# Split weight slots and small address gaps in the SBUF layout of the dense phases

A Trainium2 kernel in raw Bass, reviewed for correctness before it was run.

## The reference

~~~python
import math
import jax
import jax.numpy as jnp
from jax import lax
import numpy as np
D_MODEL = 1024
BATCH = 1
SEQ = 256
DEPTH = 2
N_A_LAYERS = DEPTH // 2
N_B_LAYERS = DEPTH - N_A_LAYERS
N_DENSE_LAYERS = (DEPTH + 1) // 2
N_MOE_LAYERS = DEPTH // 2
HGRN_EXPAND = 128
HGRN_HEADS = D_MODEL // HGRN_EXPAND
HGRN_DK = HGRN_EXPAND
HGRN_DV = D_MODEL // HGRN_HEADS
HGRN_CHUNK = 64
SWA_HEAD_DIM = 64
SWA_Q_HEADS = D_MODEL // SWA_HEAD_DIM
SWA_KV_HEADS = 4
SWA_GROUP = SWA_Q_HEADS // SWA_KV_HEADS
WINDOW = 128
REL_BUCKETS = 32
REL_MAX_DIST = 128
D_FF_DENSE = 2816
N_EXPERTS = 8
TOP_K = 2
D_FF_EXPERT = 3584
MOE_BLOCK = 256
NORM_EPS = 1e-6
kernel_name = 'hybrid_hgrn2_swa_yoco_moe'
def rmsnorm(x, gain):
    xf = x.astype(jnp.float32)
    y = xf * lax.rsqrt(jnp.mean(xf * xf, axis=-1, keepdims=True) + NORM_EPS)
    return (y * gain.astype(jnp.float32)).astype(x.dtype)
def hgrn2_mixer(hn, w_in, lb, g_norm, w_out):
    B, S, _ = hn.shape
    nc = S // HGRN_CHUNK
    proj = hn @ w_in
    q, f_raw, i_in, o_gate = jnp.split(proj, 4, axis=-1)
    lbf = lb.astype(jnp.float32)
    f = lbf + (1.0 - lbf) * jax.nn.sigmoid(f_raw.astype(jnp.float32))
    log_f = jnp.log(f)
    k = 1.0 - f
    def to_chunks(t, d):
        return t.astype(jnp.float32).reshape(B, nc, HGRN_CHUNK, HGRN_HEADS, d).transpose(1, 0, 3, 2, 4)
    qc = to_chunks(q, HGRN_DK)
    kc = to_chunks(k, HGRN_DK)
    vc = to_chunks(i_in, HGRN_DV)
    gc = to_chunks(log_f, HGRN_DK)
    causal = jnp.tril(jnp.ones((HGRN_CHUNK, HGRN_CHUNK), dtype=bool))
    def chunk_step(state, inp):
        qt, kt, vt, gt = inp
        b = jnp.cumsum(gt, axis=2)
        rel = b[:, :, :, None, :] - b[:, :, None, :, :]
        decay = jnp.exp(jnp.where(causal[:, :, None], rel, -jnp.inf))
        scores = jnp.einsum('bhtd,bhsd,bhtsd->bhts', qt, kt, decay)
        o = scores @ vt + jnp.einsum('bhtd,bhde->bhte', qt * jnp.exp(b), state)
        b_last = b[:, :, -1:, :]
        new_state = jnp.exp(b_last[:, :, 0, :])[..., None] * state + jnp.einsum(
            'bhsd,bhse->bhde', kt * jnp.exp(b_last - b), vt)
        return new_state, o
    s0 = jnp.zeros((B, HGRN_HEADS, HGRN_DK, HGRN_DV), jnp.float32)
    _, o = lax.scan(chunk_step, s0, (qc, kc, vc, gc))
    o = o.transpose(1, 0, 3, 2, 4).reshape(B, S, HGRN_HEADS, HGRN_DV)
    o = rmsnorm(o, g_norm).reshape(B, S, HGRN_HEADS * HGRN_DV)
    o = o * jax.nn.silu(o_gate.astype(jnp.float32))
    return o.astype(hn.dtype) @ w_out
def shared_kv(h, kv_norm, kv_w, k_gain):
    B, S, _ = h.shape
    nb = S // WINDOW
    hn = rmsnorm(h, kv_norm)
    kv = hn @ kv_w
    k, v = jnp.split(kv, 2, axis=-1)
    k = rmsnorm(k.reshape(B, S, SWA_KV_HEADS, SWA_HEAD_DIM), k_gain)
    v = v.reshape(B, S, SWA_KV_HEADS, SWA_HEAD_DIM)
    def band(t):
        tp = jnp.pad(t.astype(jnp.float32), ((0, 0), (WINDOW, 0), (0, 0), (0, 0)))
        tb = tp.reshape(B, nb + 1, WINDOW, SWA_KV_HEADS, SWA_HEAD_DIM)
        return jnp.concatenate([tb[:, :-1], tb[:, 1:]], axis=2)
    return band(k), band(v)
def rel_bucket(n):
    max_exact = REL_BUCKETS // 2
    nf = jnp.maximum(n, 1).astype(jnp.float32)
    large = max_exact + (jnp.log(nf / max_exact) / math.log(REL_MAX_DIST / max_exact)
                         * (REL_BUCKETS - max_exact)).astype(jnp.int32)
    large = jnp.minimum(large, REL_BUCKETS - 1)
    return jnp.where(n < max_exact, n, large)
def swa_attention(hn, k_band, v_band, w_q, q_gain, sink, rel_bias, w_o):
    B, S, _ = hn.shape
    nb = S // WINDOW
    q = (hn @ w_q).reshape(B, S, SWA_Q_HEADS, SWA_HEAD_DIM)
    q = rmsnorm(q, q_gain)
    qb = q.astype(jnp.float32).reshape(B, nb, WINDOW, SWA_KV_HEADS, SWA_GROUP, SWA_HEAD_DIM)
    scores = jnp.einsum('bnqkgd,bnskd->bnkgqs', qb, k_band) * (SWA_HEAD_DIM ** -0.5)
    qi = jnp.arange(WINDOW)[:, None]
    kj = jnp.arange(2 * WINDOW)[None, :]
    dist = qi + WINDOW - kj
    in_win = (dist >= 0) & (dist < WINDOW)
    bias = rel_bias.astype(jnp.float32)[rel_bucket(jnp.maximum(dist, 0))]
    bias = bias.transpose(2, 0, 1).reshape(SWA_KV_HEADS, SWA_GROUP, WINDOW, 2 * WINDOW)
    first_ok = (jnp.arange(nb)[:, None] > 0) | (jnp.arange(2 * WINDOW)[None, :] >= WINDOW)
    valid = in_win[None, :, :] & first_ok[:, None, :]
    logits = jnp.where(valid[None, :, None, None], scores + bias, -jnp.inf)
    sink_l = sink.astype(jnp.float32).reshape(SWA_KV_HEADS, SWA_GROUP)[None, None, :, :, None, None]
    m = jnp.maximum(jnp.max(logits, axis=-1, keepdims=True), sink_l)
    p = jnp.exp(logits - m)
    probs = p / (jnp.sum(p, axis=-1, keepdims=True) + jnp.exp(sink_l - m))
    out = jnp.einsum('bnkgqs,bnskd->bnqkgd', probs, v_band).reshape(B, S, SWA_Q_HEADS * SWA_HEAD_DIM)
    return out.astype(hn.dtype) @ w_o
def swiglu(hn, w_gate, w_up, w_down):
    return (jax.nn.silu(hn @ w_gate) * (hn @ w_up)) @ w_down
def moe_swiglu(hn, w_router, w_gate, w_up, w_down):
    B, S, D = hn.shape
    T = B * S
    A = T * TOP_K
    xt = hn.reshape(T, D)
    logits = (xt @ w_router).astype(jnp.float32)
    top_logit, top_idx = lax.top_k(logits, TOP_K)
    gates = jax.nn.softmax(top_logit, axis=-1)
    flat_e = top_idx.reshape(A)
    flat_tok = jnp.repeat(jnp.arange(T, dtype=jnp.int32), TOP_K)
    flat_g = gates.reshape(A)
    order = jnp.argsort(flat_e, stable=True)
    s_e = flat_e[order]
    s_tok = flat_tok[order]
    s_g = flat_g[order]
    counts = jnp.bincount(flat_e, length=N_EXPERTS)
    padded = (counts + MOE_BLOCK - 1) // MOE_BLOCK * MOE_BLOCK
    pad_end = jnp.cumsum(padded)
    pad_start = pad_end - padded
    grp_start = jnp.cumsum(counts) - counts
    dest = pad_start[s_e] + jnp.arange(A) - grp_start[s_e]
    m_pad = A + N_EXPERTS * MOE_BLOCK
    n_blk = m_pad // MOE_BLOCK
    row_tok = jnp.zeros((m_pad,), jnp.int32).at[dest].set(s_tok)
    row_g = jnp.zeros((m_pad,), jnp.float32).at[dest].set(s_g)
    blk_e = jnp.minimum(jnp.searchsorted(pad_end, jnp.arange(n_blk) * MOE_BLOCK, side='right'),
                        N_EXPERTS - 1)
    xs = xt[row_tok].reshape(n_blk, MOE_BLOCK, D)
    def expert_block(args):
        xb, e = args
        hid = jax.nn.silu(xb @ w_gate[e]) * (xb @ w_up[e])
        return hid @ w_down[e]
    yb = lax.map(expert_block, (xs, blk_e)).reshape(m_pad, D)
    y = jnp.zeros((T, D), hn.dtype).at[row_tok].add(
        (yb.astype(jnp.float32) * row_g[:, None]).astype(hn.dtype))
    return y.reshape(B, S, D)
def setup_inputs(seed: int = 0) -> dict:
    key = jax.random.key(seed)
    ks = jax.random.split(key, 24)
    D = D_MODEL
    f32 = jnp.float32
    def w(k, shape, fan_in):
        return jax.random.normal(k, shape, f32) * (fan_in ** -0.5)
    def gain(k, shape):
        return 1.0 + 0.05 * jax.random.normal(k, shape, f32)
    q_width = SWA_Q_HEADS * SWA_HEAD_DIM
    kv_width = 2 * SWA_KV_HEADS * SWA_HEAD_DIM
    return {
        'x': jax.random.normal(ks[0], (BATCH, SEQ, D), f32),
        'hgrn_w_in': w(ks[1], (N_A_LAYERS, D, 4 * D), D),
        'hgrn_lb': 0.1 * jax.random.normal(ks[2], (DEPTH + 1, D), f32),
        'hgrn_gnorm': gain(ks[3], (N_A_LAYERS, HGRN_DV)),
        'hgrn_w_out': w(ks[4], (N_A_LAYERS, D, D), D),
        'swa_w_q': w(ks[5], (N_B_LAYERS, D, q_width), D),
        'swa_q_gain': gain(ks[6], (N_B_LAYERS, SWA_HEAD_DIM)),
        'swa_sink': jax.random.normal(ks[7], (N_B_LAYERS, SWA_Q_HEADS), f32),
        'swa_w_o': w(ks[8], (N_B_LAYERS, q_width, D), q_width),
        'kv_norm': gain(ks[9], (D,)),
        'kv_w': w(ks[10], (D, kv_width), D),
        'k_gain': gain(ks[11], (SWA_HEAD_DIM,)),
        'rel_bias': 0.5 * jax.random.normal(ks[12], (REL_BUCKETS, SWA_Q_HEADS), f32),
        'attn_norm': gain(ks[13], (DEPTH, D)),
        'ffn_norm': gain(ks[14], (DEPTH, D)),
        'ffn_w_gate': w(ks[15], (N_DENSE_LAYERS, D, D_FF_DENSE), D),
        'ffn_w_up': w(ks[16], (N_DENSE_LAYERS, D, D_FF_DENSE), D),
        'ffn_w_down': w(ks[17], (N_DENSE_LAYERS, D_FF_DENSE, D), D_FF_DENSE),
        'moe_router': w(ks[18], (N_MOE_LAYERS, D, N_EXPERTS), D),
        'moe_w_gate': w(ks[19], (N_MOE_LAYERS, N_EXPERTS, D, D_FF_EXPERT), D),
        'moe_w_up': w(ks[20], (N_MOE_LAYERS, N_EXPERTS, D, D_FF_EXPERT), D),
        'moe_w_down': w(ks[21], (N_MOE_LAYERS, N_EXPERTS, D_FF_EXPERT, D), D_FF_EXPERT),
    }
def reference(x, hgrn_w_in, hgrn_lb, hgrn_gnorm, hgrn_w_out, swa_w_q, swa_q_gain, swa_sink,
              swa_w_o, kv_norm, kv_w, k_gain, rel_bias, attn_norm, ffn_norm, ffn_w_gate,
              ffn_w_up, ffn_w_down, moe_router, moe_w_gate, moe_w_up, moe_w_down):
    h = x
    lb_all = jnp.cumsum(jax.nn.softmax(hgrn_lb.astype(jnp.float32), axis=0), axis=0)
    k_band = None
    v_band = None
    for l in range(DEPTH):
        hn = rmsnorm(h, attn_norm[l])
        if l < N_A_LAYERS:
            a = l
            h = h + hgrn2_mixer(hn, hgrn_w_in[a], lb_all[l], hgrn_gnorm[a], hgrn_w_out[a])
        else:
            bi = l - N_A_LAYERS
            h = h + swa_attention(hn, k_band, v_band, swa_w_q[bi], swa_q_gain[bi], swa_sink[bi],
                                  rel_bias, swa_w_o[bi])
        hn = rmsnorm(h, ffn_norm[l])
        if l % 2 == 0:
            h = h + swiglu(hn, ffn_w_gate[l // 2], ffn_w_up[l // 2], ffn_w_down[l // 2])
        else:
            h = h + moe_swiglu(hn, moe_router[l // 2], moe_w_gate[l // 2], moe_w_up[l // 2],
                               moe_w_down[l // 2])
        if l == N_A_LAYERS - 1:
            k_band, v_band = shared_kv(h, kv_norm, kv_w, k_gain)
    return h
_drawn_inputs = setup_inputs
def setup_inputs(seed=0):
    import zlib
    import numpy as np
    out = dict(_drawn_inputs(seed))
    spreads = {}
    factors = {}
    for name, (base, spread) in spreads.items():
        noise = np.random.default_rng([zlib.crc32(name.encode()), seed]).standard_normal(out[name].shape)
        drawn = base * np.exp(spread * noise) if base else spread * noise
        out[name] = jnp.asarray(drawn.astype(out[name].dtype))
    for name, factor in factors.items():
        out[name] = (out[name] * factor).astype(out[name].dtype)
    return out
~~~

## The kernel before

This version passed the check below.

Parts that the change does not touch are left out, as marked.

~~~python
import math
import itertools
from contextlib import ExitStack
import numpy as np
import concourse.bass as bass
from concourse import mybir
P = 128
D = 1024
KT = D // P
T = 256
TT = T // P
HEADS, HD = 8, 128
CH = 64
NCH = T // CH
QH, KVH, AD = 16, 4, 64
GRP = QH // KVH
WIN = 128
BUCKETS, MAX_DIST = 32, 128
FF = 2816
E, FE = 8, 3584
FKT = FE // P
LOOP_SLOT = 128
EPS = 1e-6
MASKED = -1e30
CW = 2048
RAW, SPLIT = 6, 3
LEAD = 2
N_IN, N_OUT, N_FF, N_DOWN, N_K, N_Q, N_V, N_O = 16, 4, 2 * FF // 256, FF // 256, 1, 4, 1, 4
C_OUT = N_IN
C_FF = C_OUT + N_OUT
C_DOWN = C_FF + N_FF
C_KV = C_DOWN + N_DOWN
C_Q = C_KV + N_K
C_V = C_Q + N_Q
C_O = C_V + N_V
C_MOE = C_O + N_O
CAP, GRPS, GTOK = 96, 3, 32
SUPERS = ((0, 384), (1536, 512))
N_UP, N_DN = 4 * KT, FE // 256
N_LOADS = N_UP + N_DN
LOAD_SIZES = [4 * SUPERS[i // (2 * KT)][1] for i in range(N_UP)] + [2 * D] * N_DN
LOAD_ENDS = list(itertools.accumulate(LOAD_SIZES))
RING = LOAD_ENDS[-1] // 3
SIGNALS = N_LOADS // 2
def ring_offset(k):
    return (LOAD_ENDS[k] - LOAD_SIZES[k]) % RING
def overwritten(k):
    last = LOAD_ENDS[k] - 1 - RING
    if last < 0:
        last += LOAD_ENDS[-1]
        return next(m for m in range(N_LOADS) if LOAD_ENDS[m] > last) - N_LOADS
    return next(m for m in range(N_LOADS) if LOAD_ENDS[m] > last)
MAX_ITEMS = 13
ROWS = 1408
ZERO_ROW = ROWS - 1
K_ID, K_ANTI, K_TRI, K_STRICT, K_IOTA, K_HOT, K_MASK, K_END = 0, 128, 256, 640, 768, 896, 1280, 1664
K_ZERO, K_ALL = K_END, K_END + D
def shape_constants():
# ... lines 59 to 69 left out
    for m in range(3 * P):
# ... lines 71 to 77 left out
        else:
            c[:, K_MASK + m] = MASKED
    return c
def build_program(nc, a, out):
    f32, f32r = mybir.dt.float32, mybir.dt.float32r
    i32, u32 = mybir.dt.int32, mybir.dt.uint32
    ALU, ACT, AX = mybir.AluOpType, mybir.ActivationFunctionType, mybir.AxisListType
    MUL, ADD, SUB = ALU.mult, ALU.add, ALU.subtract
    def plain(ap):
        return ap.bitcast(f32)
    w_in = a["hgrn_w_in"][0]
    deep = lambda w, c, n: w[:, c:c + n].rearrange("(k p) c -> p k c", p=P)
    flat = lambda w, r, n: w[r:r + n, :].rearrange("(k p) c -> p k c", p=P)
    stream = []
    for part in (1, 0, 2, 3):
# ... lines 93 to 103 left out
    def up_source(e, i):
        sup, half, kt = i // (2 * KT), i // KT % 2, i % KT
        at, n = SUPERS[sup]
        w = a["moe_w_up"] if half else a["moe_w_gate"]
        return w[0][bass.ds(e, 1), P * kt:P * kt + P, at:at + 4 * n].rearrange("e p c -> p (e c)")
    def down_source(e, i):
        r = 256 * i
        return a["moe_w_down"][0][bass.ds(e, 1), r:r + 256, :].rearrange("e (p k) c -> p (e k) c", k=2)
    scratch = nc.dram_tensor("bias_rows", [QH, 3 * P], f32, kind="Internal").ap()
    slot_rows = nc.dram_tensor("slot_rows", [ROWS, D], f32, kind="Internal").ap()
    x_rows = slot_rows.rearrange("r (q d) -> (r q) d", q=4)
    ctx = ExitStack()
    with ctx:
        def sb(stack, name, shape, dt=f32):
            return stack.enter_context(nc.sbuf_tensor(name, shape, dt))
        def sem(name):
            return ctx.enter_context(nc.semaphore(name))
        raw = sb(ctx, "raw", [P, RAW, CW])
        h = sb(ctx, "h", [P, TT, D])
        with ExitStack() as over:
            early = sb(over, "early", [P, TT, 2, D])
        ht_hi = sb(ctx, "ht_hi", [P, KT, T], f32r)
        ht_lo = sb(ctx, "ht_lo", [P, KT, T], f32r)
        xs = sb(ctx, "xs", [P, TT, D])
        const = sb(ctx, "const", [P, K_END])
        vecs = sb(ctx, "vecs", [48, P])
        cols = sb(ctx, "cols", [P, 64])
        gain_row = sb(ctx, "gain_row", [P, D])
        gnorm = sb(ctx, "gnorm", [P, HD])
        qgain = sb(ctx, "qgain", [P, AD])
        kgain = sb(ctx, "kgain", [P, AD])
        sink = sb(ctx, "sink", [P, QH])
        rel = sb(ctx, "rel", [BUCKETS, QH])
        router = sb(ctx, "router", [P, KT, E])
        bias_row = sb(ctx, "bias_row", [QH, 3 * P])
        tok_sum = sb(ctx, "tok_sum", [P, 4, TT])
        tok_rstd = sb(ctx, "tok_rstd", [P, 4, TT])
        rstd_row = sb(ctx, "rstd_row", [P, T])
        eps = sb(ctx, "eps", [P, 1])
        warm = sb(ctx, "warm", [P, 1])
        minus_half = sb(ctx, "minus_half", [P, TT])
        ssq = sb(ctx, "ssq", [P, 32])
        rstd = sb(ctx, "rstd", [P, 32])
        lb = sb(ctx, "lb", [P, 8, 8])
        items = sb(ctx, "items", [1, 32], i32)
        end_base = sb(ctx, "end_base", [P, 1])
        end_pos = sb(ctx, "end_pos", [P, TT, 2])
        in_end = sb(ctx, "in_end", [P, TT, 2])
        away = sb(ctx, "away", [P, TT, 2])
        early_slot = sb(ctx, "early_slot", [P, TT, 2], u32)
        dense = ExitStack()
        w_hi = sb(dense, "w_hi", [P, SPLIT, CW], f32r)
        w_lo = sb(dense, "w_lo", [P, SPLIT, CW], f32r)
        s = ExitStack()
        fT = sb(s, "fT", [P, HEADS, T])
        qT = sb(s, "qT", [P, HEADS, T])
        gT = sb(s, "gT", [P, HEADS, T])
        eT = sb(s, "eT", [P, HEADS, T])
        q_from = [sb(s, f"q_from{j}", [P, HEADS, NCH - 1 - j, CH]) for j in range(NCH - 1)]
        val = sb(s, "val", [P, TT, D])
        og = sb(s, "og", [P, TT, D])
        sc = sb(s, "sc", [P, 2, 3 * P])
        mid = sb(s, "mid", [P, HEADS, NCH])
        tot = sb(s, "tot", [P, HEADS, NCH])
        dec = sb(s, "dec", [P, 6, HEADS])
        s.close()
        s = ExitStack()
        mid_hi = sb(s, "mid_hi", [P, FF // P, T], f32r)
        mid_lo = sb(s, "mid_lo", [P, FF // P, T], f32r)
        ff_silu = sb(s, "ff_silu", [P, 2, 512])
        ff_hid = sb(s, "ff_hid", [P, 2, 512])
        s.close()
        s = ExitStack()
        bias_rev = sb(s, "bias_rev", [P, QH, 2 * P])
        vt = sb(s, "vt", [P, TT, 256])
        kT = sb(s, "kT", [P, KVH, T])
        aqT = sb(s, "aqT", [P, QH // 2, T])
        prs = [sb(s, "pr0", [P, 12, P])]
        pTs = [sb(s, "pT0", [P, 12, P])]
        kvs = ExitStack()
        kv_hi = sb(kvs, "kv_hi", [P, KT, T], f32r)
        kv_lo = sb(kvs, "kv_lo", [P, KT, T], f32r)
        kvs.close()
        pairs = ExitStack()
        prs.append(sb(pairs, "pr1", [P, 12, P]))
        pTs.append(sb(pairs, "pT1", [P, 12, P]))
        pairs.close()
        over_kv = sb(s, "over_kv", [P, 2 * KT * T])
# ... lines 192 to 198 left out
        s.close()
        dense.close()
        more_ring = sb(ctx, "more_ring", [P, RING - RAW * CW])
        xT = sb(ctx, "xT", [P, GRPS, KT, GTOK])
        sel = sb(ctx, "sel", [P, TT, CAP])
        xr = sb(ctx, "xr", [P, GRPS, D // 4])
        slot = sb(ctx, "slot", [P, TT, 2, 4], u32)
        steps = sb(ctx, "steps", [P, 44])
        quarters = sb(ctx, "quarters", [P, 4])
# ... lines 208 to 216 left out
        e_hid = sb(s, "e_hid", [P, GRPS, 512])
        hidT = [sb(s, f"hidT{i}", [P, GRPS, n // GTOK, GTOK]) for i, (at, n) in enumerate(SUPERS)]
        s.close()
        hnT = sb(ctx, "hnT", [P, KT, T])
# ... lines 221 to 238 left out
        banks = [ctx.enter_context(nc.psum_tensor(f"bank{i}", [P, 512], f32)) for i in range(8)]
        turn = banks[6:8]
        raw_full = [sem(f"raw_full{i}") for i in range(RAW)]
        hi_ready = sem("hi_ready")
        split_ready = sem("split_ready")
        chunk_used = sem("chunk_used")
        tile_done = sem("tile_done")
# ... lines 246 to 277 left out
        first_full = sem("first_full")
        first_hi = sem("first_hi")
        first_lo = sem("first_lo")
        keys_ready = sem("keys_ready")
        q_normed = sem("q_normed")
# ... lines 283 to 334 left out
        spread = [[sem(f"spread{t}{i}") for i in range(2)] for t in range(TT)]
        xr_loaded = sem("xr_loaded")
        y_stored = sem("y_stored")
        fetched = [[sem(f"fetched{t}{i}") for i in range(2)] for t in range(TT)]
        early_ready = sem("early_ready")
        early_added = sem("early_added")
        end_turned = sem("end_turned")
        end_sel_ready = sem("end_sel_ready")
        end_full = sem("end_full")
        combined = sem("combined")
        stored = sem("stored")
        sp_pace = sem("sp_pace")
        pool_pace = sem("pool_pace")
        act_pace = sem("act_pace")
        block = ctx.enter_context(nc.Block())
        def proj_bank(c):
            return banks[c % 4] if c < 12 else banks[4 + c % 2]
        def split_view(buf, c, width):
            return buf[:, c % SPLIT, :].rearrange("p (k c) -> p k c", c=width)
        def ring_place(k):
            at, size, first = ring_offset(k), LOAD_SIZES[k], (RAW - C_MOE % RAW) * CW
            flat = raw[:, :, :].rearrange("p r c -> p (r c)")
            if at < first:
                assert at + size <= first
                at += C_MOE % RAW * CW
            elif at < RAW * CW:
                assert at + size <= RAW * CW
                at -= first
            else:
                flat, at = more_ring, at - RAW * CW
            return flat[:, at:at + size]
        LOGIT_BANKS = ([banks[2], banks[3], banks[0]], [banks[4], banks[5], banks[1]])
        PAIR_BANKS = [banks[0], banks[1], banks[4], banks[5]]
        HGRN_OUT = [[banks[2], banks[3]], [banks[0], banks[1]]]
        OUT_BANKS = [[banks[2], banks[3]], [banks[0], banks[4]]]
        TURN_ATT = 3 + HEADS + 4 + TT + 4 + 4 * KVH
        GROUPS = ((0, 0), (0, 1), (1, 0), (1, 1))
        FRESH_1 = [banks[4], banks[5], banks[2], banks[3]]
        FRESH_2 = {(0, 0): banks[6], (0, 1): banks[7], (1, 0): banks[4], (1, 1): banks[5]}
        LO_FFN, LO_KV, LO_Q = 4, 8, 12
        END_BANKS = [banks[1], banks[2], banks[5], banks[0]]
        TURN0 = TURN_ATT
        H_MOE = 8
        RAW_TURN = {(0, 0): banks[1], (0, 1): banks[5], (1, 0): banks[6], (1, 1): banks[7]}
        LOGITS = [banks[2][:, 0:E], banks[1][:, 0:E]]
        RANKS = [banks[0][:, 0:E], banks[6][:, 0:E]]
        COUNTS = banks[2][:, 2 * E:3 * E]
        def normal_rows(t, c):
            quarter = lambda row: row.rearrange("p (m c i) -> p m c i", c=4, i=GTOK)[:, :, c, :]
            return nc.vector.scalar_tensor_tensor(out=xs[:, t, 256 * c:256 * c + 256].rearrange("p (m i) -> p m i", i=GTOK),
                                               in0=quarter(h[:, t, :]), scalar=tok_rstd[:, 3, t:t + 1],
                                               in1=quarter(gain_row[:, :]), op0=MUL, op1=MUL)
        @block.sync
        def _(sp):
# ... lines 389 to 398 left out
            ]
            for c, src in enumerate(stream):
                if c == 4:
                    for param, values in loads:
# ... lines 403 to 405 left out
                if c >= RAW:
                    sp.wait_ge(split_ready, c - RAW + 1)
                dst = raw[:, c % RAW, :].rearrange("p (k c) -> p k c", k=src.shape[1])
                if c == 0:
                    sp.dma_start(dst[:, 0:4, :], src[:, 0:4, :]).then_inc(first_full, 16)
# ... lines 411 to 419 left out
            def wait_used(n, k):
# ... lines 421 to 427 left out
                sp.sem_inc(sp_pace, 1)
            in_raw = sum(end <= RAW * CW for end in LOAD_ENDS)
            first_lap = sum(end <= RING for end in LOAD_ENDS)
            for k in range(in_raw):
                sp.wait_ge(split_ready, C_MOE - RAW + (LOAD_ENDS[k] - 1) // CW + 1)
                load(0, k)
            sp.wait_ge(chunk_used, C_MOE)
# ... lines 435 to 468 left out
        def _(pool):
# ... lines 470 to 490 left out
            for t in range(TT):
                if t == 1:
                    for half in range(2):
                        pool.wait_ge(h_part, H_MOE + 2 + half + 1)
                        cut = slice(512 * half, 512 * half + 512)
                        by_block = lambda row: row.rearrange("p (m c i) -> p m c i", c=4, i=GTOK)
                        nc.gpsimd.tensor_tensor(xs[:, 1, :].rearrange("p (c m i) -> p m c i", c=4, i=GTOK)[:, 4 * half:4 * half + 4],
                                                by_block(h[:, 1, cut]), by_block(gain_row[:, cut]), MUL).then_inc(gained, 1)
# ... lines 499 to 506 left out
            for t in range(TT):
                for i in range(2):
                    for c in range(4):
                        pool.wait_ge(up_used, 8 * t + 4 * i + c + 1)
                        pool.sem_inc(pool_pace, 1)
                        to = bass.IndirectOffsetOnAxis(ap=slot[:, t, i, c:c + 1], axis=0)
                        nc.gpsimd.indirect_dma_start(out=x_rows, out_offset=to, in_=xs[:, t, 256 * c:256 * c + 256],
                                                     in_offset=None).then_inc(spread[t][i], 16)
# ... lines 515 to 526 left out
                    rows = early[:, t, i, :]
                    then(nc.gpsimd.tensor_scalar(rows, rows, gate[:, t, i:i + 1], None, MUL))
                    if i:
                        pool.wait_ge(early_added, t + 1)
                    nc.gpsimd.tensor_tensor(h[:, t, :], h[:, t, :], rows, ADD).then_inc(early_added, 1)
        @block.scalar
        def _(act):
            own = [0]
            nxt = [0]
            ta = [0]
            def then(ins):
                own[0] += 1
                ins.then_inc(act_own, 1)
                act.wait_ge(act_own, own[0])
            def round_chunk(c, slot_raw, raw_count, slot):
                act.wait_ge(raw_full[slot_raw], raw_count)
                if not (isinstance(c, int) and c < SPLIT):
                    act.wait_ge(chunk_used, c - (SPLIT - 1))
                nc.scalar.activation(w_hi[:, slot, :], raw[:, slot_raw, :], ACT.Copy).then_inc(hi_ready, 1)
            def round_to(c_last):
                while nxt[0] <= c_last:
                    c = nxt[0]
                    round_chunk(c, c % RAW, 16 * (c // RAW + 1), c % SPLIT)
                    nxt[0] += 1
            def head_roots(at, n, width, count):
                act.wait_ge(ssq_ready, count)
                nc.scalar.activation(rstd[:, at:at + n], ssq[:, at:at + n], ACT.Sqrt, bias=eps[:, :], scale=1.0 / width).then_inc(root_ready, 1)
            def norm_stats(i, tiles=range(TT)):
                for t in tiles:
                    if i:
                        act.wait_ge(h_part, 4 * (i - 1) + 2 * t + 2)
                    spare = hidT[1][:, 0:2, :, :].rearrange("p g m t -> p (g m t)") if i == 3 else xs[:, t, :]
                    nc.scalar.activation(spare, h[:, t, :], ACT.Square, accum_out=tok_sum[:, i, t:t + 1]).then_inc(stats_ready, 1)
            def fresh_round(hi, gain_at, turned_at, group):
                t, half = group
                act.wait_ge(fresh_turned, turned_at + 2 * t + half + 1)
                for k in range(4):
                    kt = 4 * half + k
                    ins = nc.scalar.activation(hi[:, kt, P * t:P * t + P], FRESH_2[group][:, P * k:P * k + P], ACT.Copy,
                                               scale=cols[:, gain_at + kt:gain_at + kt + 1])
                ins.then_inc(fresh_hi, 1)
            def turn_split(hi, u):
                act.wait_ge(turned, ta[0] + 1)
                bank = turn[ta[0] % 2]
                nc.scalar.activation(hi[:, 2 * u:2 * u + 2, :], bank[:, :].rearrange("p (k t) -> p k t", k=2),
                                     ACT.Copy).then_inc(turn_hi, 1)
                ta[0] += 1
            act.dma_start(bias_row[:, 0:P], a["attn_norm"].rearrange("l (r c) -> (l r) c", c=P)).then_inc(gain_loaded, 16)
            act.dma_start(const[:, 0:P], a["shape_constants"][:, 0:P]).then_inc(ident_loaded, 16)
            for dst, src in ((vecs[0:16, :], a["ffn_norm"].rearrange("l (r c) -> (l r) c", c=P)),
                             (vecs[16:24, :], a["kv_norm"].rearrange("(r c) -> r c", c=P)),
                             (vecs[24:48, :], a["hgrn_lb"].rearrange("l (r c) -> (l r) c", c=P))):
                act.dma_start(dst, src).then_inc(vecs_loaded, 16)
            act.dma_start(const[:, P:K_HOT], a["shape_constants"][:, P:K_HOT]).then_inc(consts_loaded, 16)
            act.wait_ge(eps_ready, 1)
            nc.scalar.activation(warm[:, :], eps[:, :], ACT.Square)
            act.wait_ge(x_loaded[0], 16)
            norm_stats(0, [0])
            def round_x(pairs):
                for u in pairs:
                    act.wait_ge(fresh_turned, u + 1)
                    for k in range(2):
                        kt = 2 * u + k
                        ins = nc.scalar.activation(ht_hi[:, kt, :], FRESH_1[u][:, T * k:T * k + T], ACT.Copy,
                                                   scale=cols[:, kt:kt + 1])
                    ins.then_inc(fresh_hi, 1)
            half_chunk = lambda buf, part: buf[:, 0, 1024 * part:1024 * part + 1024]
            act.wait_ge(turn_free, 1)
            round_x((0, 1))
            act.wait_ge(first_full, 16)
            nc.scalar.activation(half_chunk(w_hi, 0), half_chunk(raw, 0), ACT.Copy).then_inc(first_hi, 1)
            round_x((2, 3))
            act.wait_ge(raw_full[0], 16)
            nc.scalar.activation(half_chunk(w_hi, 1), half_chunk(raw, 1), ACT.Copy).then_inc(hi_ready, 1)
            nxt[0] = 1
            round_to(LEAD - 1)
            act.wait_ge(x_loaded[1], 16)
            norm_stats(0, [1])
            act.wait_ge(lb_logit, 1)
            nc.scalar.activation(lb[:, 0:3, :], lb[:, 0:3, :], ACT.Exp).then_inc(lb_exp, 1)
            ta[0] += 3
            flatT = lambda buf: buf[:, :, :].rearrange("p h t -> p (h t)")
            for c in range(N_IN):
                round_to(c + LEAD)
                if c >= 8:
                    act.wait_ge(chunk_used, c + 1)
                if c == 8:
                    act.wait_ge(rstd_ready, 1)
                if c == 3:
                    act.wait_ge(bias_made, 1)
                    act.dma_start(scratch, bias_row[:, :]).then_inc(bias_stored, 16)
                bank = proj_bank(c)
# ... lines 619 to 623 left out
                elif part >= 2:
                    dst = val if part == 2 else og
                    for t in range(TT):
                        ins = nc.scalar.activation(dst[:, t, 256 * i:256 * i + 256], bank[:, 256 * t:256 * t + 256],
                                                   ACT.Copy if part == 2 else ACT.Silu, scale=tok_rstd[:, 0, t:t + 1])
                    ins.then_inc(proj_free, 1)
                if c == 4:
# ... lines 631 to 668 left out
            for b in range(FF // 256):
# ... lines 670 to 675 left out
                nc.scalar.activation(mid_hi[:, 2 * b:2 * b + 2, :], ff_hid[:, b % 2, :].rearrange("p (k t) -> p k t", k=2),
                                     ACT.Copy).then_inc(mid_rounded, 1)
            round_to(C_KV)
            norm_stats(2, [0])
            for group in GROUPS:
                fresh_round(kv_hi, 32, 8, group)
            round_to(C_Q)
            for j, group in enumerate(GROUPS):
                act.wait_ge(fresh_lo, LO_KV + j + 1)
                fresh_round(ht_hi, 8, 8, group)
# ... lines 686 to 693 left out
            for t in range(TT):
                mine = tok_rstd[:, 2, t:t + 1]
                keys = banks[0][:, 256 * t:256 * t + 256]
                nc.scalar.activation(kk[:, t, :], keys, ACT.Copy, scale=mine).then_inc(kv_out, 1)
                nc.scalar.activation(ksq[:, t, :], keys, ACT.Square, scale=mine).then_inc(kv_out, 1)
            round_to(C_Q + 2)
# ... lines 700 to 716 left out
            def att_round(g):
                use = ta[0] + 4 * g + 3
                act.wait_ge(turned, use + 1)
                nc.scalar.activation(ht_hi[:, 2 * g:2 * g + 2, :],
                                     turn[use % 2][:, :].rearrange("p (k t) -> p k t", k=2), ACT.Copy).then_inc(turn_hi, 1)
            for g in range(KVH):
                if g >= 2:
# ... lines 724 to 735 left out
                if g == 0:
                    act.wait_ge(chunk_used, C_V + 1)
                    for t in range(TT):
                        nc.scalar.activation(vt[:, t, :], banks[1][:, 256 * t:256 * t + 256], ACT.Copy,
                                             scale=tok_rstd[:, 2, t:t + 1]).then_inc(kv_out, 1)
            att_round(KVH - 2)
# ... lines 742 to 746 left out
            def rows_copy(group):
                t, half = group
                act.wait_ge(raw_turned, 2 * t + half + 1)
                nc.scalar.activation(hnT[:, 4 * half:4 * half + 4, P * t:P * t + P],
                                     RAW_TURN[group][:, :].rearrange("p (k t) -> p k t", k=4), ACT.Copy).then_inc(rows_turned_act, 1)
            norm_stats(3, [0])
            rows_copy((0, 0))
# ... lines 754 to 757 left out
            act.wait_ge(rstd_ready, 3 + TT)
            nc.scalar.activation(xs[:, 1, :], xs[:, 1, :], ACT.Copy, scale=tok_rstd[:, 3, 1:2]).then_inc(hn_ready[1], 1)
            act.wait_ge(gap_ready, 1)
            nc.scalar.activation(gate[:, :, 1:2], gate[:, :, 1:2], ACT.Exp).then_inc(gap_exp, 1)
# ... lines 762 to 765 left out
            with act.Fori(0, n_items) as n:
                for sup, (_, w) in enumerate(SUPERS):
                    act.wait_ge(up_used, n * N_UP + (2 * sup + 1) * KT)
                    if sup:
# ... lines 770 to 772 left out
                act.wait_ge(dn_used, n * N_DN + N_DN)
                nc.scalar.activation(yb[:, 0:512], banks[6][0:CAP, :], ACT.Copy)
                nc.scalar.activation(yb[0:GTOK, 768:1024], banks[6][CAP:P, 0:256], ACT.Copy)
                nc.scalar.activation(yb[GTOK:2 * GTOK, 768:1024], banks[6][CAP:P, 256:512], ACT.Copy).then_inc(yb_ready, 1)
                act.wait_ge(yb_ready, n * 2 + 3)
                act.sem_inc(act_pace, 1)
                act.dma_start(slot_rows[bass.ds(n * CAP, CAP), :], yb[:, :]).then_inc(y_stored, 16)
                act.wait_ge(y_stored, n * 16 + 16)
                act.sem_inc(act_pace, 1)
        @block.vector
        def _(dve):
            own = [0]
            nxt = [0]
            td = [0]
            def then(ins):
                own[0] += 1
                ins.then_inc(dve_own, 1)
                dve.wait_ge(dve_own, own[0])
            def rest_chunk(c, slot_raw, slot):
                dve.wait_ge(hi_ready, c + 1)
                nc.vector.tensor_tensor(w_lo[:, slot, :], raw[:, slot_raw, :], plain(w_hi[:, slot, :]), SUB).then_inc(split_ready, 1)
            def rest_to(c_last):
                while nxt[0] <= c_last:
                    c = nxt[0]
                    rest_chunk(c, c % RAW, c % SPLIT)
                    nxt[0] += 1
            def fresh_rest(hi, lo, gain_at, lo_at, group):
                t, half = group
                dve.wait_ge(fresh_hi, lo_at + 2 * t + half + 1)
                for k in range(4):
                    kt = 4 * half + k
                    ins = nc.vector.scalar_tensor_tensor(
                        out=lo[:, kt, P * t:P * t + P], in0=FRESH_2[group][:, P * k:P * k + P],
                        scalar=cols[:, gain_at + kt:gain_at + kt + 1], in1=plain(hi[:, kt, P * t:P * t + P]), op0=MUL, op1=SUB)
                ins.then_inc(fresh_lo, 1)
            def copy_row(i):
                dve.wait_ge(row_full, i + 1)
                nc.vector.tensor_copy(rstd_row[:, :], banks[5][:, 0:T]).then_inc(row_ready, 1)
            def turn_rest(hi, lo, u):
                dve.wait_ge(turn_hi, rounded[0] + 1)
                bank = turn[td[0] % 2]
                nc.vector.tensor_tensor(lo[:, 2 * u:2 * u + 2, :], bank[:, :].rearrange("p (k t) -> p k t", k=2),
                                        plain(hi[:, 2 * u:2 * u + 2, :]), SUB).then_inc(turn_free, 1)
                td[0] += 1
                rounded[0] += 1
# ... lines 818 to 831 left out
                if scale is None:
                    nc.vector.tensor_tensor(part, part, bank[:, :], ADD).then_inc(h_part, 1)
                else:
                    nc.vector.scalar_tensor_tensor(out=part, in0=bank[:, :], scalar=scale, in1=part, op0=MUL, op1=ADD).then_inc(h_part, 1)
            rounded = [0]
            nc.vector.memset(eT[:, 0, 0:P], 0.0).then_inc(blank_ready, 1)
            nc.vector.memset(eps[:, :], EPS).then_inc(eps_ready, 1)
            turn_copy(cols[:, 0:16], 16)
            dve.wait_ge(turn_free, 1)
            def rest_x(pairs):
                for u in pairs:
                    dve.wait_ge(fresh_hi, u + 1)
                    for k in range(2):
                        kt = 2 * u + k
                        ins = nc.vector.scalar_tensor_tensor(
                            out=ht_lo[:, kt, :], in0=FRESH_1[u][:, T * k:T * k + T], scalar=cols[:, kt:kt + 1],
                            in1=plain(ht_hi[:, kt, :]), op0=MUL, op1=SUB)
                    ins.then_inc(fresh_lo, 1)
            half_chunk = lambda buf, part: buf[:, 0, 1024 * part:1024 * part + 1024]
            rest_x((0, 1))
            dve.wait_ge(first_hi, 1)
            nc.vector.tensor_tensor(half_chunk(w_lo, 0), half_chunk(raw, 0), plain(half_chunk(w_hi, 0)), SUB).then_inc(first_lo, 1)
            rest_x((2, 3))
            dve.wait_ge(hi_ready, 1)
            nc.vector.tensor_tensor(half_chunk(w_lo, 1), half_chunk(raw, 1), plain(half_chunk(w_hi, 1)), SUB).then_inc(split_ready, 1)
            nxt[0] = 1
            rest_to(LEAD - 1)
            turn_copy(cols[:, 16:64], 48)
            dve.wait_ge(turn_free, 2)
            l = [cols[:, 40 + 8 * i:48 + 8 * i] for i in range(3)]
            then(nc.vector.tensor_tensor(lb[:, 3, :], l[0], l[1], ALU.max))
            then(nc.vector.tensor_tensor(lb[:, 3, :], lb[:, 3, :], l[2], ALU.max))
            nc.vector.tensor_tensor(lb[:, 0:3, :], cols[:, 40:64].rearrange("p (l k) -> p l k", l=3),
                                    lb[:, 3:4, :].to_broadcast([P, 3, 8]), SUB).then_inc(lb_logit, 1)
            dve.wait_ge(lb_exp, 1)
            then(nc.vector.tensor_tensor(lb[:, 4, :], lb[:, 0, :], lb[:, 1, :], ADD))
            then(nc.vector.tensor_tensor(lb[:, 4, :], lb[:, 4, :], lb[:, 2, :], ADD))
            then(nc.vector.reciprocal(lb[:, 5, :], lb[:, 4, :]))
            then(nc.vector.tensor_tensor(lb[:, 6, :], lb[:, 0, :], lb[:, 5, :], MUL))
            then(nc.vector.tensor_scalar(lb[:, 7, :], lb[:, 6, :], -1.0, 1.0, MUL, ADD))
            def chunks(buf):
                return buf[:, :, :].rearrange("p h (c s) -> p h c s", s=CH)
            def mask_scores(hd):
                dve.wait_ge(turned, td[0] + 1)
# ... lines 876 to 879 left out
                td[0] += 1
            flatT = lambda buf: buf[:, :, :].rearrange("p h t -> p (h t)")
            def scale_features(c):
                dst = fT if c < 4 else qT
# ... lines 884 to 887 left out
            for c in range(N_IN):
# ... lines 889 to 918 left out
                if c == 6:
                    then(nc.vector.tensor_copy(mid[:, :, :], chunks(eT)[:, :, :, CH // 2 - 1]))
                    then(nc.vector.tensor_copy(tot[:, :, :], chunks(eT)[:, :, :, CH - 1]))
                    nc.vector.tensor_tensor(chunks(gT), chunks(eT), mid[:, :, :].unsqueeze(3).to_broadcast([P, HEADS, NCH, CH]),
                                            SUB).then_inc(rel_ready, 1)
                if c == 7:
                    dve.wait_ge(rel_ready, 1)
# ... lines 926 to 930 left out
                    for j in range(NCH - 1):
                        for i in range(j + 1, NCH):
                            ins = nc.vector.tensor_tensor(dec[:, k, :], mid[:, :, i], mid[:, :, j], SUB)
                            k += 1
                    ins.then_inc(decays, 1)
# ... lines 936 to 992 left out
            rest_to(C_FF)
            add = lambda t, half: add_part(C_FF - 1, 0, (t, half), HGRN_OUT[t][half], None)
            rest = lambda t, half: fresh_rest(ht_hi, ht_lo, 16, LO_FFN, (t, half))
            add(0, 0)
            add(0, 1)
# ... lines 998 to 1004 left out
            for b in range(FF // 256):
# ... lines 1006 to 1021 left out
                if b >= 1:
                    dve.wait_ge(mid_rounded, b)
                    nc.vector.tensor_tensor(mid_lo[:, 2 * b - 2:2 * b, :], ff_hid[:, (b - 1) % 2, :].rearrange("p (k t) -> p k t", k=2),
                                            plain(mid_hi[:, 2 * b - 2:2 * b, :]), SUB).then_inc(mid_split, 1)
                dve.wait_ge(silu_ready, b + 1)
                dve.wait_ge(chunk_used, g + 2)
# ... lines 1028 to 1031 left out
            nc.vector.tensor_tensor(mid_lo[:, 2 * b - 2:2 * b, :], ff_hid[:, (b - 1) % 2, :].rearrange("p (k t) -> p k t", k=2),
                                    plain(mid_hi[:, 2 * b - 2:2 * b, :]), SUB).then_inc(mid_split, 1)
            rest_to(C_KV)
            down_to = [[banks[4], banks[5]], [banks[2], banks[3]]]
            add = lambda t, half: add_part(C_KV - 1, 3, (t, half), down_to[t][half], tok_rstd[:, 1, t:t + 1])
            rest = lambda t, half: fresh_rest(kv_hi, kv_lo, 32, LO_KV, (t, half))
            add(0, 0)
            add(0, 1)
# ... lines 1040 to 1049 left out
            dve.wait_ge(kv_out, 2 * TT)
            heads = lambda ap: ap.rearrange("p (n e) -> p n e", e=AD)
            kflat = kk[:, :, :].rearrange("p t c -> p (t c)")
            nc.vector.tensor_reduce(ssq[:, 0:TT * KVH], heads(ksq[:, :, :].rearrange("p t c -> p (t c)")), AX.X, ADD).then_inc(ssq_ready, 1)
# ... lines 1054 to 1084 left out
            def largest(g):
# ... lines 1086 to 1092 left out
                then(nc.vector.tensor_tensor(mx[:, g, :, :], mx[:, g, :, :], snk, ALU.max))
                nc.vector.tensor_tensor(sinkd[:, g, :, :], snk, mx[:, g, :, :], SUB)
                nc.vector.tensor_scalar(negm[:, g, :, :], mx[:, g, :, :], -1.0, None, MUL).then_inc(negm_ready, 1)
            def normalise(g):
# ... lines 1097 to 1104 left out
            def att_rest(g):
                dve.wait_ge(turn_hi, rounded[0] + 1)
                nc.vector.tensor_tensor(ht_lo[:, 2 * g:2 * g + 2, :], turn[td[0] % 2][:, :].rearrange("p (k t) -> p k t", k=2),
                                        plain(ht_hi[:, 2 * g:2 * g + 2, :]), SUB).then_inc(turn_free, 1)
                rounded[0] += 1
                td[0] += 1
# ... lines 1111 to 1128 left out
            rest_to(C_MOE - 1)
            add = lambda t, half: add_part(C_MOE - 1, 6, (t, half), OUT_BANKS[t][half], None)
            add(0, 0)
            add(0, 1)
# ... lines 1133 to 1174 left out
            for j in range(GRPS):
                dve.wait_ge(gathered, j + 1)
                nc.vector.transpose(xT[:, j, :, :].rearrange("p k t -> p (k t)"), banks[GRPS + j][:, 0:256]).then_inc(x_ready, 1)
            every_choice = lambda ap: ap.rearrange("p t i -> p (t i)").unsqueeze(2)
            nc.vector.tensor_scalar(big[:, :, :], rank0[:, :, :], float(CAP), float(CAP), ALU.is_ge, MUL)
            then(nc.vector.tensor_tensor(rank[:, :, :], rank0[:, :, :], base[:, :].unsqueeze(1).to_broadcast([P, TT, E]), ADD))
# ... lines 1181 to 1251 left out
        def _(pe):
# ... lines 1253 to 1289 left out
            def to_features(c, bank, hi, lo, fresh=None):
                pe.wait_ge(split_ready, c + 1)
                wh, wl = split_view(w_hi, c, 256), split_view(w_lo, c, 256)
                for half in range(2):
# ... lines 1294 to 1299 left out
                ins.then_inc(chunk_used, 1)
            def to_rows(c, width, kts, k0, n_k, hi, lo, dst, since=None, tell=False, fresh=None, then_turn=None):
                pe.wait_ge(split_ready, c + 1)
                wh, wl = split_view(w_hi, c, width), split_view(w_lo, c, width)
                for t in range(TT):
# ... lines 1305 to 1344 left out
            def first_features(bank):
                wh, wl = split_view(w_hi, 0, 256), split_view(w_lo, 0, 256)
                for part in range(2):
                    if part:
                        pe.wait_ge(split_ready, 1)
                    else:
                        pe.wait_ge(first_lo, 1)
                    for half in range(2):
                        cut, dst = slice(P * half, P * half + P), bank[:, 256 * half:256 * half + 256]
# ... lines 1354 to 1555 left out
            def finish_out(t, q):
                tok, cut = slice(P * t, P * t + P), slice(512 * q, 512 * q + 512)
                for i in (2, 3):
                    if t == q == 0:
                        pe.wait_ge(turn_free, attended[i])
                        pe.wait_ge(split_ready, C_O + i + 1)
                    wh, wl = split_view(w_hi, C_O + i, D), split_view(w_lo, C_O + i, D)
                    for k in range(2):
# ... lines 1564 to 1672 left out
_INS = ["x", "hgrn_w_in", "hgrn_lb", "hgrn_gnorm", "hgrn_w_out", "swa_w_q", "swa_q_gain", "swa_sink", "swa_w_o",
        "kv_norm", "kv_w", "k_gain", "rel_bias", "attn_norm", "ffn_norm", "ffn_w_gate", "ffn_w_up", "ffn_w_down",
        "moe_router", "moe_w_gate", "moe_w_up", "moe_w_down"]
def kernel(**inputs):
# ... lines 1677 to 1681 left out
    aps = {name: nc.dram_tensor(f"in_{name}", v.shape, mybir.dt.from_np(v.dtype), kind="ExternalInput").ap()
           for name, v in arrays.items()}
    out = nc.dram_tensor("out", (1, T, D), mybir.dt.float32, kind="ExternalOutput").ap()
# ... lines 1685 to 1688 left out
~~~

## The change

The change staggers the SBUF start addresses of the operands that the dense matmuls stream. The rounded and remainder weight buffers become six separate tensors with gaps of 0 to 16 words between them, and unused tensors put gaps of a few words before or between `ht_hi`/`ht_lo` and `mid_hi`/`mid_lo`. Every view is rewritten to pick its slot from a list, while the data flow and semaphores stay as they were.

~~~diff
--- before.py
+++ after.py
@@ -122,8 +122,9 @@
         h = sb(ctx, "h", [P, TT, D])
         with ExitStack() as over:
             early = sb(over, "early", [P, TT, 2, D])
         ht_hi = sb(ctx, "ht_hi", [P, KT, T], f32r)
+        sb(ctx, "ht_gap", [P, 8])
         ht_lo = sb(ctx, "ht_lo", [P, KT, T], f32r)
         xs = sb(ctx, "xs", [P, TT, D])
         const = sb(ctx, "const", [P, K_END])
         vecs = sb(ctx, "vecs", [48, P])
@@ -151,10 +152,13 @@
         in_end = sb(ctx, "in_end", [P, TT, 2])
         away = sb(ctx, "away", [P, TT, 2])
         early_slot = sb(ctx, "early_slot", [P, TT, 2], u32)
         dense = ExitStack()
-        w_hi = sb(dense, "w_hi", [P, SPLIT, CW], f32r)
-        w_lo = sb(dense, "w_lo", [P, SPLIT, CW], f32r)
+        w_hi, w_lo = [], []
+        for place, (buf, gap) in enumerate(zip([w_hi] * SPLIT + [w_lo] * SPLIT, (0, 16, 4, 12, 12, 16))):
+            if gap:
+                sb(dense, f"w_gap{place}", [P, gap])
+            buf.append(sb(dense, f"w_split{place}", [P, CW], f32r))
         s = ExitStack()
         fT = sb(s, "fT", [P, HEADS, T])
         qT = sb(s, "qT", [P, HEADS, T])
         gT = sb(s, "gT", [P, HEADS, T])
@@ -167,9 +171,11 @@
         tot = sb(s, "tot", [P, HEADS, NCH])
         dec = sb(s, "dec", [P, 6, HEADS])
         s.close()
         s = ExitStack()
+        sb(s, "mid_gap0", [P, 24])
         mid_hi = sb(s, "mid_hi", [P, FF // P, T], f32r)
+        sb(s, "mid_gap1", [P, 8])
         mid_lo = sb(s, "mid_lo", [P, FF // P, T], f32r)
         ff_silu = sb(s, "ff_silu", [P, 2, 512])
         ff_hid = sb(s, "ff_hid", [P, 2, 512])
         s.close()
@@ -349,9 +355,9 @@
         block = ctx.enter_context(nc.Block())
         def proj_bank(c):
             return banks[c % 4] if c < 12 else banks[4 + c % 2]
         def split_view(buf, c, width):
-            return buf[:, c % SPLIT, :].rearrange("p (k c) -> p k c", c=width)
+            return buf[c % SPLIT][:, :].rearrange("p (k c) -> p k c", c=width)
         def ring_place(k):
             at, size, first = ring_offset(k), LOAD_SIZES[k], (RAW - C_MOE % RAW) * CW
             flat = raw[:, :, :].rearrange("p r c -> p (r c)")
             if at < first:
@@ -541,9 +547,9 @@
             def round_chunk(c, slot_raw, raw_count, slot):
                 act.wait_ge(raw_full[slot_raw], raw_count)
                 if not (isinstance(c, int) and c < SPLIT):
                     act.wait_ge(chunk_used, c - (SPLIT - 1))
-                nc.scalar.activation(w_hi[:, slot, :], raw[:, slot_raw, :], ACT.Copy).then_inc(hi_ready, 1)
+                nc.scalar.activation(w_hi[slot][:, :], raw[:, slot_raw, :], ACT.Copy).then_inc(hi_ready, 1)
             def round_to(c_last):
                 while nxt[0] <= c_last:
                     c = nxt[0]
                     round_chunk(c, c % RAW, 16 * (c // RAW + 1), c % SPLIT)
@@ -589,16 +595,16 @@
                         kt = 2 * u + k
                         ins = nc.scalar.activation(ht_hi[:, kt, :], FRESH_1[u][:, T * k:T * k + T], ACT.Copy,
                                                    scale=cols[:, kt:kt + 1])
                     ins.then_inc(fresh_hi, 1)
-            half_chunk = lambda buf, part: buf[:, 0, 1024 * part:1024 * part + 1024]
+            half_chunk = lambda buf, part: buf[:, 1024 * part:1024 * part + 1024]
             act.wait_ge(turn_free, 1)
             round_x((0, 1))
             act.wait_ge(first_full, 16)
-            nc.scalar.activation(half_chunk(w_hi, 0), half_chunk(raw, 0), ACT.Copy).then_inc(first_hi, 1)
+            nc.scalar.activation(half_chunk(w_hi[0][:, :], 0), half_chunk(raw[:, 0, :], 0), ACT.Copy).then_inc(first_hi, 1)
             round_x((2, 3))
             act.wait_ge(raw_full[0], 16)
-            nc.scalar.activation(half_chunk(w_hi, 1), half_chunk(raw, 1), ACT.Copy).then_inc(hi_ready, 1)
+            nc.scalar.activation(half_chunk(w_hi[0][:, :], 1), half_chunk(raw[:, 0, :], 1), ACT.Copy).then_inc(hi_ready, 1)
             nxt[0] = 1
             round_to(LEAD - 1)
             act.wait_ge(x_loaded[1], 16)
             norm_stats(0, [1])
@@ -789,9 +795,9 @@
                 ins.then_inc(dve_own, 1)
                 dve.wait_ge(dve_own, own[0])
             def rest_chunk(c, slot_raw, slot):
                 dve.wait_ge(hi_ready, c + 1)
-                nc.vector.tensor_tensor(w_lo[:, slot, :], raw[:, slot_raw, :], plain(w_hi[:, slot, :]), SUB).then_inc(split_ready, 1)
+                nc.vector.tensor_tensor(w_lo[slot][:, :], raw[:, slot_raw, :], plain(w_hi[slot][:, :]), SUB).then_inc(split_ready, 1)
             def rest_to(c_last):
                 while nxt[0] <= c_last:
                     c = nxt[0]
                     rest_chunk(c, c % RAW, c % SPLIT)
@@ -846,15 +852,15 @@
                         ins = nc.vector.scalar_tensor_tensor(
                             out=ht_lo[:, kt, :], in0=FRESH_1[u][:, T * k:T * k + T], scalar=cols[:, kt:kt + 1],
                             in1=plain(ht_hi[:, kt, :]), op0=MUL, op1=SUB)
                     ins.then_inc(fresh_lo, 1)
-            half_chunk = lambda buf, part: buf[:, 0, 1024 * part:1024 * part + 1024]
+            half_chunk = lambda buf, part: buf[:, 1024 * part:1024 * part + 1024]
             rest_x((0, 1))
             dve.wait_ge(first_hi, 1)
-            nc.vector.tensor_tensor(half_chunk(w_lo, 0), half_chunk(raw, 0), plain(half_chunk(w_hi, 0)), SUB).then_inc(first_lo, 1)
+            nc.vector.tensor_tensor(half_chunk(w_lo[0][:, :], 0), half_chunk(raw[:, 0, :], 0), plain(half_chunk(w_hi[0][:, :], 0)), SUB).then_inc(first_lo, 1)
             rest_x((2, 3))
             dve.wait_ge(hi_ready, 1)
-            nc.vector.tensor_tensor(half_chunk(w_lo, 1), half_chunk(raw, 1), plain(half_chunk(w_hi, 1)), SUB).then_inc(split_ready, 1)
+            nc.vector.tensor_tensor(half_chunk(w_lo[0][:, :], 1), half_chunk(raw[:, 0, :], 1), plain(half_chunk(w_hi[0][:, :], 1)), SUB).then_inc(split_ready, 1)
             nxt[0] = 1
             rest_to(LEAD - 1)
             turn_copy(cols[:, 16:64], 48)
             dve.wait_ge(turn_free, 2)
~~~

## The check

The check is the build for the chip, then a run in the instruction-level simulator with its race detector on. The run must end, and the outputs must be finite and agree with the reference within bounds. The ways it can end:

A. it passes
B. a data race: two accesses to the same memory (SBUF, PSUM or DRAM) that nothing orders, a PSUM bank conflict among them
C. a semaphore race: a wait that different increments can meet, or an increment or clear that is not ordered with a wait and can change what the wait sees
D. deadlock or hang: instructions wait on each other for ever, whether the build finds the cycle, the simulator stops, or the run times out
E. NaN or inf turns up in an output or on the way
F. wrong values: finite, but they differ from the reference by more than the check allows
G. a read of memory that was never written or still holds another tile's data, or an access out of bounds
H. the build refuses the kernel: no space, an operand or instruction that the hardware rules do not allow, or a check of the builder such as low-precision accumulation
I. the chip stops the program with an error

## The review, before the run

No semaphore, wait or instruction order changes. What changes is addresses, so the risk lies in regions that different phases share. Offsets below are fp32 words per partition.

**Indexing of the split slots.** `split_view` now takes `buf[c % SPLIT][:, :]`. `round_chunk` and `rest_chunk` use `w_hi[slot][:, :]` and `w_lo[slot][:, :]`. `half_chunk` receives 2-D views of slot 0. Shapes and dtypes are the same as before. Any left-out use of `w_hi[:, slot, :]` would fail on a list; none is visible.

**Space.** The HGRN scope is the largest whose members are all shown. Persistent tensors come to about 24557 words, the weight slots 12348 and the scope 16240, so about 53145. The Trainium skill's SBUF page gives about 208 KiB usable, which is 53248 words. It fits, narrowly; coarse allocator rounding could spend the margin.

**`early` over `ht_hi`/`ht_lo`.** `early` has 4096 words and the pair with its gap spans 4104. It therefore still ends inside `ht_lo` and does not reach `xs`. Safe.

**`more_ring` and the MoE tensors.** `more_ring` has 28672 − 12288 = 16384 words. It used to end where `bias_rev` ended; now the last words of `bias_rev` fall under `xT`. Loads beyond `raw` wait for `chunk_used >= C_MOE`, and `xT` is written after the gather, when attention is over. Safe.

**`bias_rev` over `mid_hi`.** From the scope base, `bias_rev` is [0, 4096) and `mid_hi` starts at 24. `bias_rev` still touches only kt 0 to 15, so a wait counted for those kts still covers it.

**`ff_hid` over `og`.** It reaches 32 words into `og`, which is consumed well before the FFN. Safe.

**`kv_hi` over `mid_lo`.** From the scope base, `kv_hi` starts at 4096+512+1024+2048+1536+1536 = 10752.
- Before, `mid_lo` started at 5632, so its kt 20 started at 5632+5120 = 10752 too. `kv_hi[:, 0:2, :]` lay exactly on `mid_lo[:, 20:22, :]`, token for token. Writing tile 0 of `kv_hi` destroyed only tile 0 of `mid_lo`, which must be finished before tile 0 of `h` can be complete.
- After, `mid_gap0` and `mid_gap1` move `mid_lo` to 5664 while `kv_hi` stays at 10752. The match is off by 32 words.
- `kv_hi` kt 0, tile 0 is [10752, 10880) and meets `mid_lo` kt 19, tile 1 in [10752, 10784).
- `kv_hi` kt 1, tile 0 is [11008, 11136) and meets `mid_lo` kt 20, tile 1 in [11008, 11040).
- `kv_hi` kt 2, tile 0 is [11264, 11392) and meets `mid_lo` kt 21, tile 1 in [11264, 11296).

The writer is ScalarE in `fresh_round(kv_hi, 32, 8, group)` for group (0, 0). Its wait is `act.wait_ge(fresh_turned, turned_at + 2 * t + half + 1)`, so 9. The earlier `norm_stats(2, [0])` waits only for tile 0 of `h`, and `round_to(C_KV)` needs only `chunk_used` of C_KV − 2. Nothing on ScalarE waits for tile 1 of the last down chunk.

The order therefore depends on where TensorE transposes group (0, 0). If that comes after all tile-1 matmuls, TensorE's program order protects the reads. If it comes between them, later tile-1 matmuls read `mid_lo` kt 20 and 21 with nothing against the overwrite.

The body of `to_rows` is left out, but its `then_turn` argument suggests transposes issued inside its tile loop. Separate `add` and `rest` lambdas called group by group, and `FRESH_2` giving tile 0 banks 6 and 7 while tile 1 accumulates in banks 2 and 3, point the same way. This place deserves the least trust.

**`kv_lo`.** It meets only the end of `ff_hid`, whose last reads precede the last down chunk through `mid_split`. Safe.

**Numerics.** The arithmetic is unchanged. On a chip, corrupted `mid_lo` words would give finite wrong values, but in the check the race detector should report first.

Chances: A 0.26, B 0.62, C 0.01, D 0.01, E 0.01, F 0.02, G 0.01, H 0.05, I 0.01.

Forecast: B

## The result

The version failed with a data race.

~~~text
RaceCondition: Single-core race (core 0)
WRITE(kv_hi) without proper synchronization with prior op READ(mid_lo) which is PE instruction #2355, but this WRITE is only synchronized with PE instructions through #2348.
Prior Instruction I-4758 :  PE Matmult out=[dt.float32@bank3_set:[[512, 128], [1, 512]]] in=[dt.float32r@w_split1_set+512:[[2048, 128], [1, 512]], dt.float32r@mid_lo_set+5248:[[5632, 128], [1, 128]]] start_tensor_calc=False stop_tensor_calc=False tile_size=(128, 128) tile_position=(0, 0) 
Current Instruction I-1184 : ACT Activation out=[dt.float32r@kv_hi_set+256:[[2048, 128], [1, 128]]] in=[dt.float32@bank6_set+128:[[512, 128], [1, 128]], 0, dt.float32@cols_set+33:[[64, 128], [1, 1]], 0] func=ActivationFunctionType.Copy 
~~~

## The repair

A later version passed the same check. Against the failing version:

~~~diff
--- before.py
+++ after.py
@@ -148,39 +148,37 @@
         lb = sb(ctx, "lb", [P, 8, 8])
         items = sb(ctx, "items", [1, 32], i32)
         end_base = sb(ctx, "end_base", [P, 1])
         end_pos = sb(ctx, "end_pos", [P, TT, 2])
         in_end = sb(ctx, "in_end", [P, TT, 2])
         away = sb(ctx, "away", [P, TT, 2])
         early_slot = sb(ctx, "early_slot", [P, TT, 2], u32)
         dense = ExitStack()
         w_hi, w_lo = [], []
-        for place, (buf, gap) in enumerate(zip([w_hi] * SPLIT + [w_lo] * SPLIT, (0, 16, 4, 12, 12, 16))):
+        for place, (buf, gap) in enumerate(zip([w_hi] * SPLIT + [w_lo] * SPLIT, (0, 16, 8, 16, 8, 16))):
             if gap:
                 sb(dense, f"w_gap{place}", [P, gap])
             buf.append(sb(dense, f"w_split{place}", [P, CW], f32r))
         s = ExitStack()
         fT = sb(s, "fT", [P, HEADS, T])
         qT = sb(s, "qT", [P, HEADS, T])
         gT = sb(s, "gT", [P, HEADS, T])
         eT = sb(s, "eT", [P, HEADS, T])
         q_from = [sb(s, f"q_from{j}", [P, HEADS, NCH - 1 - j, CH]) for j in range(NCH - 1)]
         val = sb(s, "val", [P, TT, D])
         og = sb(s, "og", [P, TT, D])
         sc = sb(s, "sc", [P, 2, 3 * P])
         mid = sb(s, "mid", [P, HEADS, NCH])
         tot = sb(s, "tot", [P, HEADS, NCH])
         dec = sb(s, "dec", [P, 6, HEADS])
         s.close()
         s = ExitStack()
-        sb(s, "mid_gap0", [P, 24])
         mid_hi = sb(s, "mid_hi", [P, FF // P, T], f32r)
-        sb(s, "mid_gap1", [P, 8])
         mid_lo = sb(s, "mid_lo", [P, FF // P, T], f32r)
         ff_silu = sb(s, "ff_silu", [P, 2, 512])
         ff_hid = sb(s, "ff_hid", [P, 2, 512])
         s.close()
         s = ExitStack()
         bias_rev = sb(s, "bias_rev", [P, QH, 2 * P])
         vt = sb(s, "vt", [P, TT, 256])
         kT = sb(s, "kT", [P, KVH, T])
         aqT = sb(s, "aqT", [P, QH // 2, T])
~~~

## Which parts matter

Each of these was run through the same check:

- only the part of the repair at lines 157 to 157 (from `for place, (buf, gap) in enumerate(zip([w_hi] * SPLIT + [w_lo] * SPLIT`) of the failing version: failed with a data race, as before
- only the part of the repair at lines 175 to 177 (from `sb(s, "mid_gap0", [P, 24])`) of the failing version: passed the check

## Why

**The lines at fault.** `sb(s, "mid_gap0", [P, 24])` and `sb(s, "mid_gap1", [P, 8])` move `mid_lo` 32 words further from the start of its scope. The attention scope, opened at the same base after `s.close()`, was not moved. Its `kv_hi` still starts at 4096+512+1024+2048+1536+1536 = 10752 words.

**What held before.** `mid_lo` started at 22·256 = 5632, so its kt 20 started at 5632+5120 = 10752. `kv_hi` kt 0 and 1 lay exactly on `mid_lo` kt 20 and 21, and tile 0 of one lay on tile 0 of the other. Tile 0 of `kv_hi` is made from finished tile 0 of `h`, so the `mid_lo` words it destroys have already been read. The ScalarE waits shown are for tile 0 of `h`; the coincidence of addresses made them enough.

**What the tool names.**
- The writer has output `kv_hi_set+256` with 128 elements, input `bank6_set+128` and scale `cols_set+33`. That is `fresh_round(kv_hi, 32, 8, group)` with group (0, 0) and k = 1, so kt 1, tile 0. Its words are [11008, 11136).
- The reader takes `mid_lo_set+5248`. Since 5248 = 20·256 + 128, this is kt 20, tile 1. With the base at 5664 its words are [10912, 11040).
- The output is bank3, which is `down_to[1][1]`: tile 1, second half. The weights are `w_split1_set+512`, the second half of the columns in `w_hi[1]`. The last down chunk is C_KV − 1 = 52, and 52 % 3 = 1.
- The two share [11008, 11040), which is 32 words, the size of the two gaps together.

**Order of events.** ScalarE waits with `act.wait_ge(fresh_turned, turned_at + 2 * t + half + 1)`, here for 9. The tool says that the write is ordered only with TensorE instructions through #2348, while the read is #2355. TensorE therefore released tile 0's first group before it had finished the tile-1 products of chunk 52, and ScalarE may overwrite words that those products still need.

The k = 0 write also lands on 32 words of `mid_lo` kt 19, tile 1. Those belong to chunk 51, earlier in TensorE's order, and no race is reported there. The k = 2 write, [11264, 11392), meets kt 21, tile 1 in [11264, 11296). By the same reasoning that is exposed too, but the tool stopped at k = 1.

**What the repair does.** Deleting the two `mid_gap` lines restores the exact overlay, and that part alone passed. The new weight gaps `(0, 16, 8, 16, 8, 16)` alone failed with a data race, as before. They shift the common base of both scopes by a few words, and they leave the distance between `mid_lo` and `kv_hi` unchanged, so they have nothing to do with this fault.

The deletion cures this race and does not merely silence the check: tile 0 of `kv_hi` no longer touches unread tile-1 words. It still leaves correctness resting on an unstated equality of addresses. Moving `kv_hi` by the same 32 words should also restore the tile-for-tile match, and making ScalarE wait for `chunk_used` to reach `C_KV` before the first group should order the write, if the last product of chunk 52 carries that increment. Both are not run, and the wait would give up some overlap of work.

**Not settled.** The body of `to_rows` is left out, so which TensorE instruction carries the ninth `fresh_turned` increment is known only through the numbers #2348 and #2355. No run shows why the weight gaps were changed, nor either `mid_gap` line removed without the other.

## On a chip

It could do harm: ScalarE could overwrite 32 words of the `mid_lo` operand before TensorE has read them, and the down projection of the last 32 tokens of tile 1 would then be finite but wrong. The Trainium skill's architecture overview says that engines run independently and that unsynchronised access to the same memory is a real hazard. Whether the write would win in practice depends on timing, which nothing shown settles.

## The review in hindsight

The review was right, and it named the pair that the tool reported: "`kv_hi` kt 1, tile 0 is [11008, 11136) and meets `mid_lo` kt 20, tile 1 in [11008, 11040)." The deciding step was computing both scopes' offsets before and after the change. That showed that the old overlay matched token for token and that the new one was off by 32 words.

It then asked what orders the writer. It found that `norm_stats(2, [0])` waits only for tile 0 of `h`, and that what the `fresh_turned` wait covers depends on where TensorE transposes group (0, 0). The position of the transposes in TensorE's order was left out, and the review inferred it from `then_turn`, the `add` and `rest` lambdas and the banks. The tool confirmed that inference.

One small looseness: it lists the kt 19 overlap beside the others without saying that it is harmless, though it then names only kt 20 and 21 as in danger. Those reads belong to chunk 51, before the last down chunk in TensorE's own order, and the tool did not report that write.

## What to carry to other kernels

When padding is added inside one scope, recompute the word ranges of every tensor in the scopes that reuse the same base, down to the tile, and compare overlaps before and after. An overlap that was safe because equal tiles lay on each other can turn into a race with no semaphore changed. For each new overlap, ask which wait orders the new writer after the old reader's last instruction; a wait for one tile does not by itself cover a tile that is read later. Padding placed before the base of both scopes moves them together, and the run that changed the weight gaps alone still failed with a data race; such padding can still shift both scopes against tensors laid from another base, such as `more_ring` here.
